# Transformer stack of attention, pooling and convolution mixers with convolutional gated feed-forwards

A Trainium2 kernel in raw Bass, and a series of changes to it. Each change is traced through the code, then its result is given.

Five engines run separate instruction streams ordered only by counting semaphores. At startup the tensor engine transposes input rows from `xrow` and parameter rows from `prow` through PSUM banks, and the vector engine copies them into `x` and `pvec`, counted by `init_turn` and `init_out`. Weight chunks arrive in two `wraw` slots; the scalar engine makes the high part `whi`, the vector engine the low part `wlo`, and `mm3` multiplies high and low parts in three matmuls. Each half layer normalises `x` with `norm`, splits the scaled result into `hh` and `hl`, runs its products through eight PSUM banks, and drains them under `squared` and `drained`. `keep_warm` matmuls write `bank(5)` only to keep the tensor engine busy.

## The inputs

The reference program's inputs, by name, type and shape:

~~~text
x: float32 [1, 512, 1024]
norm_mix_pre: float32 [2, 1024]
norm_mix_post: float32 [2, 1024]
norm_ffn_pre: float32 [2, 1024]
norm_ffn_post: float32 [2, 1024]
w_in: float32 [2, 1024, 5888]
b_gate: float32 [2, 3072]
qk_norm_q: float32 [2, 64]
qk_norm_k: float32 [2, 64]
w_pool: float32 [2, 4, 128, 128]
pool_scale: float32 [2, 512]
rpb: float32 [2, 8, 15, 31]
w_branch: float32 [2, 3, 512, 1024]
w_out: float32 [2, 1024, 1024]
w_up: float32 [2, 1024, 5632]
conv_w: float32 [2, 3, 5632]
conv_b: float32 [2, 5632]
w_down: float32 [2, 2816, 1024]
mix_pre_g_2: float32 [2, 1024]
mix_post_g_2: float32 [2, 1024]
ffn_pre_g_2: float32 [2, 1024]
ffn_post_g_2: float32 [2, 1024]
cm_w_in_2: float32 [1, 1024, 2048]
cm_b_in_2: float32 [1, 2048]
cm_dw_2: float32 [1, 31, 1024]
cm_dw_b_2: float32 [1, 1024]
cm_ln_g_2: float32 [1, 1024]
cm_ln_b_2: float32 [1, 1024]
cm_w_out_2: float32 [1, 1024, 1024]
cm_b_out_2: float32 [1, 1024]
kv_norm_g_2: float32 [1024]
w_kv_2: float32 [1024, 6144]
w_q_2: float32 [1, 1024, 3072]
w_o_2: float32 [1, 1024, 1024]
ffn_w_in_2: float32 [2, 1024, 5632]
ffn_dw_2: float32 [2, 3, 5632]
ffn_dw_b_2: float32 [2, 5632]
ffn_w_out_2: float32 [2, 2816, 1024]
~~~

## The kernel

This version passes the check below. Parts that the changes do not touch are left out, as marked.

~~~python
from contextlib import ExitStack
import numpy as np
import concourse.bass as bass
from concourse import mybir
F32 = mybir.dt.float32
F32R = mybir.dt.float32r
ALU = mybir.AluOpType
ACT = mybir.ActivationFunctionType
AX = mybir.AxisListType
P = 128
T = 512
D = 1024
KT = D // P
D_IN = 5888
FF = 2816
FT = FF // P
EPS = 1e-6
NEG = -1e30
CH = 2048
CW = CH // KT
POOL_WINDOWS = (2, 4, 8, 16)
PAD = 8
TAPS = 31
PE_TAPS = 10
GRID = 64
NA_COLS = 16
RPB_PAD = 64
E2C = 14 * GRID
SD = 128 ** -0.5
QA, KA, VA, PU, QC, KC, VC, GL = 0, 512, 640, 768, 1280, 1792, 2304, 2816
PLAN = []
# ... lines 32 to 35 left out
FIRST, DRAINS = {}, {}
# ... lines 37 to 41 left out
CHUNKS = _c
ROWS = {}
# ... lines 44 to 51 left out
ROWS_ALL = _r
ROW_TILES = -(-ROWS_ALL // P)
STEPS = {"C0": 0, "A0": 32, "C1": 64, "A1": 96, "D": 128}
POOL_STEPS = (16, 20, 24, 28)
SLOTS = 3
PAIRS = {"C0": 0, "A0": 4, "C1": 8, "A1": 12, "D": 16}
NORMS = ["pre0"]
# ... lines 59 to 62 left out
NORM = {n: i for i, n in enumerate(NORMS)}
SQUARES = {n: 8 * i for i, n in enumerate(n for n in NORMS if n != "ln_mean")}
SPLITS = ["pre0", "mg0", "pre1", "pre2", "mg1", "pre3", "pre4", "ln", "pre5", "pre6", "hq", "y", "pre7"]
SPLIT = {n: 8 * i for i, n in enumerate(SPLITS)}
SCALED = {n: 8 * i for i, n in enumerate(n for n in SPLITS if n[0] in "ph")}
def host_constants():
# ... lines 69 to 83 left out
    cmask = np.tile(np.where(inside, 0, NEG).astype(np.float32)[::-1], (2, 1))
# ... lines 85 to 88 left out
    edge = np.tile(edge.reshape(1, -1), (P, 1))
# ... lines 90 to 96 left out
class Chain:
    def __init__(self, eng, sem):
        self.eng, self.sem, self.n, self.shift = eng, sem, 0, 0
    def mark(self, ins):
        ins.then_inc(self.sem, 1)
        self.n += 1
        return self.n
    def wait(self, value):
        self.eng.wait_ge(self.sem, value + self.shift)
    def link(self, ins):
        self.wait(self.mark(ins))
def build(nc, A, out):
    with ExitStack() as ctx:
        def sb(name, cols, dt=F32, stack=ctx):
            return stack.enter_context(nc.sbuf_tensor("t_" + name, [P, cols], dt))
        def sem(name):
            return ctx.enter_context(nc.semaphore(name))
        wraw = [sb(f"wraw{s}", CH) for s in range(2)]
        whi = [sb(f"whi{s}", CH, F32R) for s in range(2)]
        wlo = [sb(f"wlo{s}", CH, F32R) for s in range(2)]
        x = sb("x", KT * T)
        base = sb("base", 5 * P)
        pvec = sb("pvec", ROW_TILES * P)
        scratch = sb("scratch", 3 * T)
        small = sb("small", 32)
        ident, headm, meanm, rotm, swapm = (base[:, i * P:(i + 1) * P] for i in range(5))
        tmp = [scratch[:, 0:T], scratch[:, T:2 * T]]
        std = scratch[:, 2 * T:3 * T]
        roots, rroots = small[:, 20:24], small[:, 24:28]
        epsc = small[:, 31:32]
        with ExitStack() as s:
            hh, hl = sb("hh", KT * T, F32R, s), sb("hl", KT * T, F32R, s)
        hbufs = ctx.enter_context(ExitStack())
        mix, sq = sb("mix", KT * T, stack=hbufs), sb("sq", KT * T, stack=hbufs)
        with ExitStack() as s:
            prow, xrow = sb("prow", ROW_TILES * P, stack=s), sb("xrow", 4 * D, stack=s)
        with ExitStack() as s:
            yh, yl = sb("yh", 12 * T, F32R, s), sb("yl", 12 * T, F32R, s)
# ... lines 135 to 152 left out
        with ExitStack() as s:
            uh, ul = sb("uh", KT * T, F32R, s), sb("ul", KT * T, F32R, s)
            UW = T + TAPS - 1
# ... lines 156 to 163 left out
        ps = ctx.enter_context(nc.psum_tensor("ps", [P, 8 * T], F32))
        def bank(b, n=1):
            return ps[:, b * T:(b + n) * T]
# ... lines 167 to 190 left out
        def col(name, i=0):
            if isinstance(i, int):
                return pvec[:, ROWS[name][0] + i:ROWS[name][0] + i + 1]
            return pvec[:, bass.ds(i + ROWS[name][0], 1)]
        def tile(buf, t, n=1):
            if isinstance(t, int):
                return buf[:, t * T:(t + n) * T]
            return buf[:, bass.ds(t * T, n * T)]
        def MEAN_BANK(name):
            return 7 if name[:4] == "post" else 6
        def permuted(ap):
            return ap.rearrange("p (l b) -> p b l", b=4)
        def by4(ap):
            return ap.rearrange("p (b l) -> p b l", b=4)
        def out_bank(f, j):
            return 4 if f < 2 and j == 0 else 2 * (j % 2)
        def backward(ap):
            return by4(ap)[:, :, ::-1]
        D_ORDER = [(kD, vD, qD), (kD, vD, qD), (kD, qD, vD)]
        FFN = [("w_up", "w_down", 0, "conv_w", "conv_b"), ("w_up", "w_down", 1, "conv_w", "conv_b"),
               ("ffn_w_in_2", "ffn_w_out_2", 0, "ffn_dw_2", "ffn_dw_b_2"),
               ("ffn_w_in_2", "ffn_w_out_2", 1, "ffn_dw_2", "ffn_dw_b_2")]
        POST = [("norm_mix_post", 0), ("norm_ffn_post", 0), ("norm_mix_post", 1), ("norm_ffn_post", 1),
                ("mix_post_g_2", 0), ("ffn_post_g_2", 0), ("mix_post_g_2", 1), ("ffn_post_g_2", 1)]
        PRE = [("norm_mix_pre", 0), ("norm_ffn_pre", 0), ("norm_mix_pre", 1), ("norm_ffn_pre", 1),
# ... lines 216 to 237 left out
        def steps_of(kind):
            if kind[0] == "D":
                return [(m, b) for m in range(2) for b in range(4)]
            return [(2 * hp + s, b) for hp in range(4) for s in range(2) for b in range(4)]
# ... lines 242 to 266 left out
            def at(c, i=None, per=0):
                if i is None:
                    return c, c % 2, c // 2
                return i * per + c, c % 2, i * (per // 2) + c // 2
            def rows(w, l):
                return w[l].rearrange("(k p) n -> p k n", p=P)
# ... lines 273 to 321 left out
        def _(pool):
            ch = Chain(pool, pool_self)
            gp = nc.gpsimd
            def tables_in(pairs, wait):
                for buf, name in pairs:
                    pool.dma_start(buf, A[name]).then_inc(tables, 16)
            nt = [0]
            def const(buf, src):
                pool.dma_start(buf, src).then_inc(tables, 16)
                nt[0] += 16
                return nt[0]
# ... lines 333 to 347 left out
            for l in range(2):
# ... lines 349 to 372 left out
                W = T + 2 * PAD
# ... lines 374 to 377 left out
                for g, w in enumerate(POOL_WINDOWS):
# ... lines 379 to 399 left out
                    ch.link(gp.tensor_scalar(mean, mean, 1.0 / w, None, ALU.mult))
                    gp.tensor_tensor(u[:, PAD:PAD + T], mean, u[:, PAD:PAD + T], ALU.subtract).then_inc(pooled, 1)
                for name in (f"post{2 * l}", f"pre{2 * l + 1}", f"post{2 * l + 1}", f"pre{2 * l + 2}"):
                    add_squares(name)
# ... lines 404 to 411 left out
        def _(act):
            ch = Chain(act, act_self)
            sc = nc.scalar
            def hi(c, i=None, per=0):
                cc, slot = (c, c % 2) if i is None else (i * per + c, c % 2)
                act.wait_ge(w_used, cc + 1)
                if isinstance(cc, int) and cc + 2 >= CHUNKS:
                    return
                act.wait_ge(w_loaded[slot], (cc // 2 + 2) * 16 if i is None else i * (per * 8) + (c // 2 + 2) * 16)
                sc.activation(whi[slot][:, :], wraw[slot][:, :], ACT.Copy).then_inc(w_hi, 1)
            def split_hi(name, src, dst, ready, n=KT):
                for t in range(n):
                    ready(t)
                    sc.activation(dst(t), src(t), ACT.Copy).then_inc(h_hi, 1)
            def root(name):
                m = NORM[name]
                if m == 0:
                    act.wait_ge(pool_self, 1)
                sc.activation(small[:, 19:20], epsc, ACT.Sqrt)
                act.wait_ge(summed, m + 1)
                sc.activation(roots, bank(MEAN_BANK(name))[:, 0:4], ACT.Sqrt, bias=epsc).then_inc(rooted, 1)
            def h_split(name, dsth, view=lambda a: a):
                for t in range(KT):
                    act.wait_ge(h_tmp, SCALED[name] + t + 1)
                    sc.activation(tile(dsth, t), tmp[t % 2], ACT.Copy).then_inc(h_hi, 1)
            def squares_of_x(name):
                for t in range(KT):
                    if name == "pre0":
                        act.wait_ge(init_out, t + 1)
                    else:
                        act.wait_ge(x_new, KT * (int(name[3:]) - 1) + t + 1)
                    sc.activation(tile(sq, t), tile(x, t), ACT.Square).then_inc(squared, 1)
            def pre(h, second=None):
                name = f"pre{h}"
                squares_of_x(name)
                for c in range(2 if h == 0 else 0):
                    act.wait_ge(w_loaded[c], 16)
                    sc.activation(whi[c][:, :], wraw[c][:, :], ACT.Copy).then_inc(w_hi, 1)
                root(name)
                h_split(name, hh)
                if second:
                    h_split("hq", qh)
            def attention(kind, n0, count, width, pbuf, from_psum, extra):
                for n in range(count + 3):
                    if n < count:
                        s = (n0 + n) % SLOTS
                        act.wait_ge(maxed, n0 + n + 1)
                        if n >= SLOTS:
                            act.wait_ge(turned, n0 + n - SLOTS + 1)
                        q = (n0 + n) % 4
                        src = from_psum((n0 + n) % 2) if from_psum else pbuf[:, s * width:(s + 1) * width]
                        sc.activation(pbuf[:, s * width:(s + 1) * width], src, ACT.Exp, bias=small[:, q:q + 1],
                                      scale={"A": 0.125, "C": 1.0, "D": SD}[kind],
                                      accum_out=small[:, 8 + q:9 + q]).then_inc(probs, 1)
                    if n in extra:
                        extra[n]()
                    if 1 <= n <= count:
                        m = n0 + n - 1
                        act.wait_ge(turned, m + 1)
                        if n >= 3:
                            act.wait_ge(weighted, m - 1)
                        src = bank(4, 2)[:, 0:768] if kind == "D" else bank(2 + m % 2)
                        sc.activation(scratch[:, (m % 2) * width:(m % 2) * width + width], src,
                                      ACT.Copy).then_inc(pt_ready, 1)
                    if kind != "D" and n >= 10 and (n - 10) % 8 == 0:
                        y_round(n0, (n - 10) // 8, 8 if kind == "C" else 0)
            def y_round(n0, hp, t0):
                act.wait_ge(weighted, n0 + 8 * hp + 8)
                src, dst = bank(4 + hp % 2), tile(yh, t0 + hp)
                if t0:
                    src, dst = backward(src), by4(dst)
                sc.activation(dst, src, ACT.Copy).then_inc(y_hi, 1)
            def out_rows(f, extra_bias=None, view=lambda a: a):
                c = FIRST[f"out{f}"]
                for j in range(4):
                    if j < 3:
                        hi(c + j)
                    for m in range(2):
                        t = 2 * j + m
                        if j == 3:
                            act.wait_ge(*((tile_done, 7 * f + 1) if m == 0 else (w_used, c + 4)))
                        b = {"bias": col(extra_bias, t)} if extra_bias else {}
                        sc.activation(view(tile(sq, t)), by4(bank(out_bank(f, j) + m)) if f == 3 else bank(out_bank(f, j) + m),
                                      ACT.Square, **b).then_inc(squared, 1)
                root(f"post{2 * f}")
                hi(c + 3)
            def ffn(f):
                fn = ACT.Gelu_apprx_tanh if f < 2 else ACT.Silu
                _, _, l, cw, cb = FFN[f]
                centre = 1 if f < 2 else 2
                c = FIRST[f"up{f}"]
                m0 = FT * f
                with act.Fori(0, FT // 2) as i:
                    for s, acc in enumerate((accv, accg)):
                        hi(c + s, i, 2)
                        for m in range(2):
                            if s == 0:
                                act.wait_ge(mid_lo, i * 2 + (m0 + m + 1))
                            r = i * 2 + (s * FT + m)
                            sc.activation(tile(acc, m), bank(2 * s + m), ACT.Identity,
                                          bias=col(cb, r + 2 * FT * l),
                                          scale=col(cw, r + 2 * FT * (3 * l + centre))).then_inc(affine, 1)
                    for m in range(2):
                        act.wait_ge(conv_done, i * 4 + (4 + 2 * m0 + 2 + m + 1))
                        sc.activation(tile(accg, m), tile(accg, m), fn).then_inc(acted, 1)
                    for m in range(2):
                        act.wait_ge(product, i * 2 + (m0 + m + 1))
                        sc.activation(tile(midh, i * 2 + m), tile(accv, m), ACT.Copy).then_inc(mid_hi, 1)
                c = FIRST[f"down{f}"]
                for half in range(2):
                    for j in range(5):
                        hi(c + 6 * half + j)
                    for t in range(4):
                        act.wait_ge(*((tile_done, 7 * f + 3 * half + t + 2) if t < 3 else (w_used, c + 6 * half + 6)))
                        sc.activation(tile(sq, 4 * half + t), bank(4 * (1 - half) + t), ACT.Square).then_inc(squared, 1)
                    if half == 0:
                        hi(c + 5)
                root(f"post{2 * f + 1}")
                hi(c + 11)
            for dst, src in param_loads[1::2]:
                act.dma_start(dst, src).then_inc(init_in[1], 16)
            pre(0)
            for l in range(2):
                c = FIRST[f"c_qkv{l}"]
                for j in range(5):
                    hi(c + j)
                attention("C", STEPS[f"C{l}"], 32, T, pC, None, {1: lambda c=c: hi(c + 5)})
                c = FIRST[f"a_qkv{l}"]
                for j in range(3):
                    hi(c + j)
                    for m in range(2 if j < 2 else 1):
                        t = 5 * l + 2 * j + m
                        if t >= 2:
                            act.wait_ge(head_sum, t - 1)
                        sc.activation(tmp[t % 2], bank(2 * (j % 2) + m), ACT.Square).then_inc(head_sq, 1)
                    for m in range(2 if j < 2 else 1):
                        t = 5 * l + 2 * j + m
                        act.wait_ge(head_sum, t + 1)
                        if t >= 1:
                            act.wait_ge(head_scaled, t)
                        sc.activation(std, bank(6), ACT.Sqrt, bias=epsc).then_inc(head_std, 1)
                c = FIRST[f"pu{l}"]
                W = T + 2 * PAD
                for j in range(2):
                    hi(c + j)
                    sc.activation(pu[:, 2 * j * W:2 * (j + 1) * W].rearrange("p (m w) -> p m w", m=2)[:, :, PAD:PAD + T],
                                  bank(2 * ((j + 1) % 2), 2).rearrange("p (m w) -> p m w", m=2), ACT.Copy).then_inc(pu_in, 1)
                def pooled_hi(g, l=l):
                    act.wait_ge(pool_out, 4 * l + g + 1)
                    sc.activation(tile(yh, 4 + g), bank(6 + g % 2), ACT.Copy, scale=col("pool_scale", 4 * l + g)).then_inc(pool_hi, 1)
                attention("A", STEPS[f"A{l}"], 32, T, pA, lambda s: bank(s),
                          {n + 1: lambda g=g: pooled_hi(g) for g, n in enumerate(POOL_STEPS)})
                c = FIRST[f"merge{l}"]
                d = DRAINS[f"merge{l}"]
                def gate(n, g, j, c=c, d=d):
                    hi(c + 3 * g + j, n, 6)
                    act.wait_ge(drained, n * 6 + (2 + d + 3 * g + j + 1))
                    sc.activation(tile(gates, 2 * j, 2), tile(gates, 2 * j, 2), ACT.Sigmoid).then_inc(gate_sig, 1)
# ... lines 570 to 601 left out
            for j in range(4):
                hi(c + 2 * j)
                hi(c + 2 * j + 1)
                for m in range(2):
                    act.wait_ge(drained, 2 + DRAINS["cm_in"] + 2 * j)
                    sc.activation(tmp[m], bank(2 * ((c + 1) % 2) + m), ACT.Sigmoid, bias=col("cm_b_in_2", 8 + 2 * j + m)).then_inc(u_sig, 1)
                tap_diagonals(j)
            for t in range(KT):
                act.wait_ge(centred, t + 1)
                sc.activation(tile(sq, t), tile(vb, t), ACT.Square).then_inc(squared, 1)
            root("ln_var")
            for t in range(KT):
                act.wait_ge(ln_scaled, t + 1)
                ch.link(sc.activation(tile(vb, t), tile(vb, t), ACT.Silu, scale=col("cm_ln_g_2", t), bias=col("cm_ln_b_2", t)))
                sc.activation(tile(uh, t), tile(vb, t), ACT.Copy).then_inc(h_hi, 1)
            out_rows(2, "cm_b_out_2")
            pre(5)
# ... lines 619 to 622 left out
                for j in range(8):
                    hi(c + 9 * hp + j)
                attention("D", STEPS["D"] + 8 * hp, 8, 768, pD, None, {1: lambda c=c + 9 * hp + 8: hi(c)})
            for t in range(KT):
                act.wait_ge(y_lo, PAIRS["D"] + t + 1)
                sc.activation(tile(qh, t), tile(yD, t), ACT.Copy).then_inc(h_hi, 1)
            out_rows(3, view=permuted)
            pre(7)
            ffn(3)
            for n in range(6):
                half, b = divmod(n, 4)
                act.wait_ge(init_turn, 11 + n + 1)
                sc.activation(xrow[:, b * D + half * T:b * D + (half + 1) * T], bank(b if half == 0 else 4 + b),
                              ACT.Copy).then_inc(out_copied, 1)
        @block.vector
        def _(dve):
            ch = Chain(dve, dve_self)
            v = nc.vector
            def lo(c, i=None, per=0):
                cc, slot = (c, c % 2) if i is None else (i * per + c, c % 2)
                dve.wait_ge(w_used, cc + 1)
                if isinstance(cc, int) and cc + 2 >= CHUNKS:
                    return
                dve.wait_ge(w_hi, cc + 3)
                v.tensor_tensor(wlo[slot][:, :], wraw[slot][:, :], whi[slot][:, :].bitcast(F32), ALU.subtract).then_inc(w_lo, 1)
            def split_lo(name, src, dsth, dstl, t0=0, t1=KT):
                for t in range(t0, t1):
                    dve.wait_ge(h_hi, SPLIT[name] + t + 1)
                    v.tensor_tensor(tile(dstl, t), tile(src, t), tile(dsth, t).bitcast(F32), ALU.subtract).then_inc(h_lo, 1)
            def rstd(name):
                n = SQUARES[name] // 8 + 1
                dve.wait_ge(rooted, n)
                ch.link(v.reciprocal(rroots, roots))
                for b in range(4):
                    ins = v.tensor_scalar(std[:, b * P:(b + 1) * P], ident, rroots[:, b:b + 1], float(D), ALU.mult, ALU.mult)
                ins.then_inc(diagonal, 1)
                dve.wait_ge(spread, n)
                return bank(MEAN_BANK(name))
            def post(h):
                rs = rstd(f"post{h}")
                name, l = POST[h]
                for t in range(KT + 1):
                    if t < KT:
                        if t >= 2:
                            dve.wait_ge(x_new, KT * h + t - 1)
                        v.scalar_tensor_tensor(out=tmp[t % 2], in0=tile(mix, t), scalar=col(name, KT * l + t), in1=rs,
                                               op0=ALU.mult, op1=ALU.mult).then_inc(x_tmp, 1)
                    if t:
                        dve.wait_ge(x_tmp, KT * h + t)
                        v.tensor_tensor(tile(x, t - 1), tile(x, t - 1), tmp[(t - 1) % 2], ALU.add).then_inc(x_new, 1)
            def h_split(name, gain, l, rs, dsth, dstl, permute):
                for t in range(KT + 1):
                    if t < KT:
                        if t >= 2 or name == "hq":
                            dve.wait_ge(h_lo, SPLIT[name] + t - 1)
                        a, r, o = tile(x, t), rs, tmp[t % 2]
                        if permute:
                            a, r, o = permuted(a), permuted(r), by4(o)
                        v.scalar_tensor_tensor(out=o, in0=a, scalar=col(gain, KT * l + t), in1=r,
                                               op0=ALU.mult, op1=ALU.mult).then_inc(h_tmp, 1)
                    if t >= 1:
                        dve.wait_ge(h_hi, SPLIT[name] + t)
                        v.tensor_tensor(tile(dstl, t - 1), tmp[(t - 1) % 2], tile(dsth, t - 1).bitcast(F32),
                                        ALU.subtract).then_inc(h_lo, 1)
            def pre(h):
                rs = rstd(f"pre{h}")
                h_split(f"pre{h}", *PRE[h], rs, hh, hl, h == 6)
                if h == 6:
                    h_split("hq", "mix_pre_g_2", 1, rs, qh, ql, True)
            def attention(kind, n0, count, width, pbuf, scores_in, pair_out, extra):
                per = 4 if kind == "D" else 8
                def divide(g):
                    q, s = g % 4, g % SLOTS
                    dve.wait_ge(probs, g + 1)
                    ch.link(v.reciprocal(small[:, 12 + q:13 + q], small[:, 8 + q:9 + q]))
                    p = pbuf[:, s * width:s * width + width]
                    v.tensor_scalar(p, p, small[:, 12 + q:13 + q], None, ALU.mult).then_inc(scaled, 1)
                for n in range(count + 4):
                    if n < count:
                        g, q, s = n0 + n, (n0 + n) % 4, (n0 + n) % SLOTS
                        dve.wait_ge(scored, g + 1)
                        m = ch.mark(scores_in(n, s, q))
                        ch.wait(m)
                        v.tensor_scalar(small[:, q:q + 1], small[:, 4 + q:5 + q], {"A": -0.125, "C": -1.0, "D": -SD}[kind],
                                        None, ALU.mult).then_inc(maxed, 1)
                    if 1 <= n < count + 1 and not (n == 2 and 1 in extra):
                        divide(n0 + n - 1)
                    if n == 1 and n in extra:
                        divide(n0 + 1)
                    if n in extra:
                        extra[n]()
                    if n >= per + 3 and (n - 3) % per == 0:
                        pair_out((n - 3) // per - 1)
            def y_rest(kind, l, t0):
                def rest(hp):
                    dve.wait_ge(y_hi, PAIRS[f"{kind}{l}"] + hp + 1)
                    src, h, dst = bank(4 + hp % 2), tile(yh, t0 + hp).bitcast(F32), tile(yl, t0 + hp)
                    if t0:
                        src, h, dst = backward(src), by4(h), by4(dst)
                    v.tensor_tensor(dst, src, h, ALU.subtract).then_inc(y_lo, 1)
                return rest
            def ffn(f):
                c = FIRST[f"up{f}"]
                m0 = FT * f
                _, _, l, cw, cb = FFN[f]
                taps = [(0, (1, T), (0, T - 1)), (2, (0, T - 1), (1, T))] if f < 2 else \
                       [(1, (1, T), (0, T - 1)), (0, (2, T), (0, T - 2))]
                per = 4
                with dve.Fori(0, FT // 2) as i:
                    start = ch.n
                    ch.shift = i * per
                    for s, acc in enumerate((accv, accg)):
                        lo(c + s, i, 2)
                        first = []
                        for n, (k, (o0, o1), (i0, i1)) in enumerate(taps):
                            for m in range(2):
                                r = i * 2 + (s * FT + m + 2 * FT * (3 * l + k))
                                if n == 0:
                                    dve.wait_ge(affine, i * 4 + (2 * m0 + 2 * s + m + 1))
                                else:
                                    ch.wait(first[m])
                                ins = v.scalar_tensor_tensor(
                                    out=tile(acc, m)[:, o0:o1], in0=bank(2 * s + m)[:, i0:i1], scalar=col(cw, r),
                                    in1=tile(acc, m)[:, o0:o1], op0=ALU.mult, op1=ALU.add)
                                if n == 0:
                                    first.append(ch.mark(ins))
                                else:
                                    ins.then_inc(conv_done, 1)
                    for m in range(2):
                        dve.wait_ge(acted, i * 2 + (m0 + m + 1))
                        v.tensor_tensor(tile(accv, m), tile(accg, m), tile(accv, m), ALU.mult).then_inc(product, 1)
                    for m in range(2):
                        dve.wait_ge(mid_hi, i * 2 + (m0 + m + 1))
                        v.tensor_tensor(tile(midl, i * 2 + m), tile(accv, m), tile(midh, i * 2 + m).bitcast(F32),
                                        ALU.subtract).then_inc(mid_lo, 1)
                    assert ch.n - start == per
                ch.shift = 0
                ch.n += per * (FT // 2 - 1)
                c = FIRST[f"down{f}"]
                for half in range(2):
                    for j in range(5):
                        lo(c + 6 * half + j)
                    if half == 0:
                        lo(c + 5)
                    for t in range(4):
                        dve.wait_ge(squared, SQUARES[f"post{2 * f + 1}"] + 4 * half + t + 1)
                        ins = v.tensor_copy(tile(mix, 4 * half + t), bank(4 * (1 - half) + t))
                    ins.then_inc(drained, 6)
                post(2 * f + 1)
                lo(c + 11)
            def out_rows(f):
                c = FIRST[f"out{f}"]
                for j in range(4):
                    if j < 3:
                        lo(c + j)
                    for m in range(2):
                        t, b = 2 * j + m, bank(out_bank(f, j) + m)
                        dve.wait_ge(squared, SQUARES[f"post{2 * f}"] + t + 1)
                        if f == 2:
                            ins = v.tensor_scalar(tile(mix, t), b, col("cm_b_out_2", t), None, ALU.add)
                        elif f == 3:
                            ins = v.tensor_copy(permuted(tile(mix, t)), by4(b))
                        else:
                            ins = v.tensor_copy(tile(mix, t), b)
                    ins.then_inc(drained, 1)
                post(2 * f)
                lo(c + 3)
            v.memset(small[:, 16:17], 0.0).then_inc(drained, 2)
            v.memset(small[:, 17:18], 0.0).then_inc(conv_done, 4)
            v.memset(small[:, 18:19], 0.0).then_inc(mid_lo, 2)
            for t in range(KT):
                dve.wait_ge(init_turn, t + 1)
                v.tensor_copy(tile(x, t), bank(t % 4)).then_inc(init_out, 1)
            for r in range(3):
                n = min(4 * P, ROWS_ALL - 4 * r * P)
                dve.wait_ge(init_turn, KT + r + 1)
                v.tensor_copy(pvec[:, 4 * r * P:4 * r * P + n], bank((4, 0, 7)[r])[:, 0:n]).then_inc(init_out, 1)
            dve.wait_ge(init_out, KT + 3)
            for c in range(2):
                dve.wait_ge(w_hi, c + 1)
                v.tensor_tensor(wlo[c][:, :], wraw[c][:, :], whi[c][:, :].bitcast(F32), ALU.subtract).then_inc(w_lo, 1)
            pre(0)
            for l in range(2):
                c = FIRST[f"c_qkv{l}"]
                def qkv_out(j, c=c):
                    lo(c + j)
                    src = bank(2 * ((c + j) % 2) if j < 4 else (6, 4)[j - 4], 2)
                    if j < 2:
                        ins = v.tensor_scalar(tile(qC, 2 * j, 2).rearrange("p (b q) -> p b q", q=P),
                                              src.rearrange("p (b q) -> p b q", q=P)[:, :, ::-1], 0.125, None, ALU.mult)
                    elif j < 4:
# ... lines 814 to 820 left out
                def scores_c(n, s, q, l=l):
# ... lines 822 to 824 left out
                    if n >= SLOTS:
                        dve.wait_ge(turned, STEPS[f"C{l}"] + n - SLOTS + 1)
                    off = (h % 2) * E2C + (6 - 2 * b) * GRID
                    return v.tensor_tensor_reduce(pC[:, s * T:(s + 1) * T], bank(n % 2), e2[hp % 2][:, off:off + T], 1.0,
                                                  2 * NEG, ALU.add, ALU.max, small[:, 4 + q:5 + q])
                attention("C", STEPS[f"C{l}"], 32, T, pC, scores_c, y_rest("C", l, 8), {1: lambda f=qkv_out: f(5)})
                def rotate(t):
# ... lines 832 to 837 left out
                    ch.link(v.tensor_tensor(dst, dst, rope[:, 0:T], ALU.mult))
                    v.tensor_tensor(dst, dst, o, ALU.add).then_inc(qk_ready, 1)
                c = FIRST[f"a_qkv{l}"]
                for j in range(3):
# ... lines 842 to 872 left out
                def scores_a(n, s, q):
                    return v.tensor_reduce(small[:, 4 + q:5 + q], bank(n % 2), AX.X, ALU.max)
                def pooled_lo(g, l=l):
                    dve.wait_ge(pool_hi, 4 * l + g + 1)
                    v.scalar_tensor_tensor(out=tile(yl, 4 + g), in0=bank(6 + g % 2), scalar=col("pool_scale", 4 * l + g),
                                           in1=tile(yh, 4 + g).bitcast(F32), op0=ALU.mult, op1=ALU.subtract).then_inc(pool_lo, 1)
# ... lines 879 to 1001 left out
                def head_out(m, n0=n0, hp=hp):
                    dve.wait_ge(weighted, n0 + 4 * m + 4)
                    v.tensor_copy(tile(yD, 2 * hp + m), bank(6 + m)).then_inc(y_lo, 1)
# ... lines 1005 to 1015 left out
        def _(pe):
            te = nc.tensor
            def mm3(out, wh, wl, xh, xl, first, last):
                te.matmul(out, wh, xh, start=first, stop=False)
                te.matmul(out, wh, xl, start=False, stop=False)
                return te.matmul(out, wl, xh, start=False, stop=last)
            def start(c, i=None, per=0, d=None):
                if i is None:
                    pe.wait_ge(w_lo, c + 1)
                    pe.wait_ge(drained, d + 1)
                else:
                    pe.wait_ge(w_lo, i * per + (c + 1))
                    pe.wait_ge(drained, i * per + (d + 1))
            def rows_out(c, bufs, split, bank0=None, tiles=2, signal=None):
                s = c % 2
                b0 = 2 * s if bank0 is None else bank0
                order = ([(m, k) for m in range(tiles) for k in range(KT)] if split is None else
                         [(m, k) for k in range(KT) for m in range(tiles)])
                for m, k in order:
                    if split is not None and m == 0:
                        pe.wait_ge(h_lo, SPLIT[split] + k + 1)
                    wh, wl = (w[s][:, k * CW + m * P:k * CW + (m + 1) * P] for w in (whi, wlo))
                    ins = mm3(bank(b0 + m), wh, wl, tile(bufs[0], k), tile(bufs[1], k), k == 0, k == KT - 1)
                    if signal and m == 0 and k == KT - 1:
                        ins.then_inc(signal, 1)
                return ins
            def tokens_out(c, bufs, c0, n, at, halfway=None):
# ... lines 1043 to 1053 left out
                return ins
            def keep_warm(n=1):
                for _ in range(n):
                    te.matmul(bank(5), meanm, base[:, 0:T], start=True, stop=True)
            def norm(name, wait=None):
                n, b0 = SQUARES[name] // 8, MEAN_BANK(name)
                for t in (0, KT - 1):
                    pe.wait_ge(*((squared, SQUARES[name] + KT) if t else (sq_added, n + 1)))
                    for b in range(4):
                        at = t * T + b * P
                        ins = te.matmul(bank(b0)[:, b:b + 1], sq[:, at:at + P], meanm[:, 0:1], start=t == b == 0,
                                        stop=t > 0 and b == 3)
                ins.then_inc(summed, 1)
                keep_warm(1)
                pe.wait_ge(diagonal, n + 1)
                te.matmul(bank(b0), meanm, std, start=True, stop=True).then_inc(spread, 1)
            def out_product(f, bufs, split):
                c, d = FIRST[f"out{f}"], DRAINS[f"out{f}"]
                for j in range(4):
                    start(c + j, d=d + j)
                    rows_out(c + j, bufs, split if j == 0 else None, bank0=out_bank(f, j),
                             signal=tile_done if j == 3 else None).then_inc(w_used, 1)
                for t in range(6, KT):
                    pe.wait_ge(squared, SQUARES[f"post{2 * f}"] + t + 1)
                    keep_warm()
                norm(f"post{2 * f}")
            def pre(h):
                for t in range(KT):
                    if h:
                        pe.wait_ge(squared, SQUARES[f"pre{h}"] + t + 1)
                        keep_warm()
                norm(f"pre{h}")
            def ffn(f):
                c, m0 = FIRST[f"up{f}"], FT * f
                pe.wait_ge(drained, 2 + DRAINS[f"up{f}"])
                with pe.Fori(0, FT // 2) as i:
                    for s in range(2):
                        pe.wait_ge(w_lo, i * 2 + (c + s + 1))
                        pe.wait_ge(conv_done, i * 4 + (2 * m0 + 2 * s + 2))
                        rows_out(c + s, (hh, hl), None if s else f"pre{2 * f + 1}", bank0=2 * s).then_inc(w_used, 1)
                c = FIRST[f"down{f}"]
                for half in range(2):
                    if half:
                        pe.wait_ge(conv_done, 4 + 2 * m0 + 2 * FT)
                    for j in range(6):
                        cc = c + 6 * half + j
                        pe.wait_ge(w_lo, cc + 1)
                        ks = range(min(4, FT - 4 * j))
                        if half == 0:
                            order = [(k, t) for k in ks for t in range(4)]
                        else:
                            order = [(k, t) for t in range(4) for k in ks]
                        if half == 0 and j == 5:
                            for k in ks:
                                pe.wait_ge(mid_lo, 2 + m0 + 4 * j + k + 1)
                            order = [(k, t) for t in range(4) for k in ks]
                        for k, t in order:
                            n, at = 4 * j + k, k * 512 + t * P
                            if half == 0 and t == 0:
                                pe.wait_ge(mid_lo, 2 + m0 + n + 1)
                            ins = mm3(bank(4 * (1 - half) + t), whi[cc % 2][:, at:at + P], wlo[cc % 2][:, at:at + P],
                                      tile(midh, n), tile(midl, n), n == 0, n == FT - 1)
                            if n == FT - 1 and t < 3:
                                ins.then_inc(tile_done, 1)
                        ins.then_inc(w_used, 1)
                        if half == 1 and j == 1:
                            pe.wait_ge(drained, 2 + DRAINS[f"down{f}"] + 6)
                for t in range(4, KT):
                    pe.wait_ge(squared, SQUARES[f"post{2 * f + 1}"] + t + 1)
                    keep_warm()
                norm(f"post{2 * f + 1}")
            def attention(kind, n0, count, scores, pbuf, weigh, v_drained=None, behind=None, extra={}):
                blocks, width = (6, 768) if kind == "D" else (4, T)
                for n in range(count + 1):
                    if n < count:
                        g = n0 + n
                        pe.wait_ge(probs if kind == "A" else maxed, g + 1)
                        if n + 2 < count:
                            scores(n + 2, g + 2)
                        pe.wait_ge(scaled, g + 1)
                        back = 1 if kind == "D" else 2
                        if n >= back:
                            pe.wait_ge(pt_ready, g - back + 1)
                        o = bank(4, 2) if kind == "D" else bank(2 + g % 2)
                        for j in range(blocks):
                            at = (g % SLOTS) * width + j * P
                            ins = te.transpose(o[:, j * P:(j + 1) * P], pbuf[:, at:at + P], ident)
                        ins.then_inc(turned, 1)
                    if n in extra:
                        extra[n]()
                    if n == count and behind:
                        behind()
                    if n == 1 and v_drained:
                        pe.wait_ge(drained, v_drained)
                    if n:
                        pe.wait_ge(pt_ready, n0 + n)
                        weigh(n - 1, n0 + n - 1)
            def weigh_pair(kind, l, vbuf):
# ... lines 1152 to 1162 left out
            pe.wait_ge(tables, 16 * 5)
            for t in range(KT):
                if t >= 4:
                    pe.wait_ge(init_out, t - 3)
                for b in range(4):
                    ins = te.transpose(bank(t % 4)[:, b * P:(b + 1) * P], xrow[:, b * D + t * P:b * D + (t + 1) * P], ident)
                ins.then_inc(init_turn, 1)
            for i in range(2):
                pe.wait_ge(init_in[i], 16 * len(param_loads[i::2]))
            pe.wait_ge(init_out, 5)
            for r in range(3):
                for j in range(min(4, ROW_TILES - 4 * r)):
                    n = 4 * r + j
                    k = min(P, ROWS_ALL - n * P)
                    ins = te.transpose(bank((4, 0, 7)[r])[:, j * P:j * P + k], prow[0:k, n * P:(n + 1) * P], ident[0:k, 0:k])
                ins.then_inc(init_turn, 1)
            pre(0)
            for l in range(2):
                c, d = FIRST[f"c_qkv{l}"], DRAINS[f"c_qkv{l}"]
                for j in range(5):
                    start(c + j, d=d + j)
                    if j == 0:
                        pe.wait_ge(drained, 2 + d)
                    if j < 4:
# ... lines 1187 to 1199 left out
                def first_a(c=FIRST[f"a_qkv{l}"], d=DRAINS[f"a_qkv{l}"]):
                    start(c, d=d)
                    rows_out(c, (hh, hl), None, bank0=0).then_inc(w_used, 1)
                attention("C", STEPS[f"C{l}"], 32, scores_c, pC, weigh_pair("C", l, vC), v_drained=2 + d + 6, behind=first_a)
                def head_mean(t, l=l):
                    n = 5 * l + t
                    pe.wait_ge(head_sq, n + 1)
                    if t:
                        pe.wait_ge(head_std, n)
                    te.matmul(bank(6), headm, tmp[n % 2], start=True, stop=True).then_inc(head_sum, 1)
                def rotate(t, l=l):
                    n = 5 * l + t
# ... lines 1212 to 1249 left out
                def pooled_out(g, l=l):
                    W = T + 2 * PAD
# ... lines 1252 to 1337 left out
                    def at(buf, i):
                        return buf[:, (2 * i + m) * T + b * P:(2 * i + m) * T + (b + 1) * P]
# ... lines 1340 to 1352 left out
                def first_scores(hp=hp, scores=scores_d):
                    pe.wait_ge(drained, 2 + d + 9 * hp + 8)
                    for n in range(2):
                        scores(n, STEPS["D"] + 8 * hp + n)
# ... lines 1357 to 1375 left out
def kernel(**inputs):
# ... lines 1377 to 1385 left out
    for n, a in arrays.items():
        maps[f"in_{n}_dram"] = a
        aps[n] = nc.dram_tensor(f"in_{n}_dram", a.shape, _mybir.dt.from_np(a.dtype), kind="ExternalInput").ap()
    out = nc.dram_tensor("out_0_dram", (1, T, D), F32, kind="ExternalOutput").ap()
# ... lines 1390 to 1393 left out
~~~

## The check

Each version is built for the chip and then run in the instruction-level simulator with its race detector on. The run must end, and the outputs must be finite and agree with the reference within bounds. A version can fail by a data race (a PSUM bank conflict among them), a semaphore race, a deadlock, NaN or inf, wrong values, a read of memory that it has not written, or a refusal by the build. The simulator fills memory that was never written with NaN and refuses most reads of bytes that still belong to an earlier tile.

## Change 1, to the kernel above

~~~diff
--- before.py
+++ after.py
@@ -444,9 +444,6 @@
             def pre(h, second=None):
                 name = f"pre{h}"
                 squares_of_x(name)
-                for c in range(2 if h == 0 else 0):
-                    act.wait_ge(w_loaded[c], 16)
-                    sc.activation(whi[c][:, :], wraw[c][:, :], ACT.Copy).then_inc(w_hi, 1)
                 root(name)
                 h_split(name, hh)
                 if second:
@@ -530,6 +527,9 @@
                 hi(c + 11)
             for dst, src in param_loads[1::2]:
                 act.dma_start(dst, src).then_inc(init_in[1], 16)
+            for c in range(2):
+                act.wait_ge(w_loaded[c], 16)
+                sc.activation(whi[c][:, :], wraw[c][:, :], ACT.Copy).then_inc(w_hi, 1)
             pre(0)
             for l in range(2):
                 c = FIRST[f"c_qkv{l}"]
@@ -629,11 +629,6 @@
             out_rows(3, view=permuted)
             pre(7)
             ffn(3)
-            for n in range(6):
-                half, b = divmod(n, 4)
-                act.wait_ge(init_turn, 11 + n + 1)
-                sc.activation(xrow[:, b * D + half * T:b * D + (half + 1) * T], bank(b if half == 0 else 4 + b),
-                              ACT.Copy).then_inc(out_copied, 1)
         @block.vector
         def _(dve):
             ch = Chain(dve, dve_self)
@@ -790,17 +785,16 @@
             v.memset(small[:, 16:17], 0.0).then_inc(drained, 2)
             v.memset(small[:, 17:18], 0.0).then_inc(conv_done, 4)
             v.memset(small[:, 18:19], 0.0).then_inc(mid_lo, 2)
-            for t in range(KT):
-                dve.wait_ge(init_turn, t + 1)
-                v.tensor_copy(tile(x, t), bank(t % 4)).then_inc(init_out, 1)
-            for r in range(3):
-                n = min(4 * P, ROWS_ALL - 4 * r * P)
-                dve.wait_ge(init_turn, KT + r + 1)
-                v.tensor_copy(pvec[:, 4 * r * P:4 * r * P + n], bank((4, 0, 7)[r])[:, 0:n]).then_inc(init_out, 1)
-            dve.wait_ge(init_out, KT + 3)
             for c in range(2):
                 dve.wait_ge(w_hi, c + 1)
                 v.tensor_tensor(wlo[c][:, :], wraw[c][:, :], whi[c][:, :].bitcast(F32), ALU.subtract).then_inc(w_lo, 1)
+            for r in range(3):
+                n = min(4 * P, ROWS_ALL - 4 * r * P)
+                dve.wait_ge(init_turn, r + 1)
+                v.tensor_copy(pvec[:, 4 * r * P:4 * r * P + n], bank(r)[:, 0:n]).then_inc(init_out, 1)
+            for t in range(KT):
+                dve.wait_ge(init_turn, 3 + t + 1)
+                v.tensor_copy(tile(x, t), bank(3 + t % 3)).then_inc(init_out, 1)
             pre(0)
             for l in range(2):
                 c = FIRST[f"c_qkv{l}"]
~~~

The first two weight splits move ahead of `pre(0)`, the vector engine's startup copies take `pvec` before `x` from renumbered banks, and the scalar engine's six closing `xrow` copies are removed. Two things are to be checked: whether every wait on `out_copied` is still met with `xrow` fully written, and whether each startup copy's `init_turn` count and bank match the tensor engine's transposes.

The six removed activations after `ffn(3)` wrote `xrow` from banks 0 to 3 (`half` 0) and 4 and 5 (`half` 1), each adding 1 to `out_copied`. The diff puts no other copy or increment in their place. That is a fault, but it stands at the end of the scalar engine's program, and the startup comes first.

The tensor engine is unchanged: `x` tiles go to `bank(t % 4)` for `init_turn` 1 to 8, `prow` rows to banks 4, 0 and 7 for 9 to 11. The vector engine now waits for 1, 2 and 3 and copies banks 0, 1 and 2, which hold `x` tiles, into `pvec`. The first of these copies raises `init_out` to 1.

The scalar engine has finished its weight splits, since the vector engine waited for `w_hi` 2. In `squares_of_x("pre0")` it waits for `init_out` 1 and squares `tile(x, 0)`. The writer of that tile is the vector engine's fourth startup copy, queued behind two more `pvec` copies. The square reads `x` before anything has written it.

Verdict: it reads memory that it has not written, or goes out of bounds.

Result: the version read memory that it had not written, or went out of bounds.

~~~text
RuntimeError: Attempt to read data for sbuf tensor t_x (id: 12) accessed memory that's uninitialized
~~~

## Change 2, to the kernel above

~~~diff
--- before.py
+++ after.py
@@ -122,6 +122,7 @@
         ident, headm, meanm, rotm, swapm = (base[:, i * P:(i + 1) * P] for i in range(5))
         tmp = [scratch[:, 0:T], scratch[:, T:2 * T]]
         std = scratch[:, 2 * T:3 * T]
+        trio = [tmp[0], tmp[1], std]
         roots, rroots = small[:, 20:24], small[:, 24:28]
         epsc = small[:, 31:32]
         with ExitStack() as s:
@@ -433,7 +434,7 @@
             def h_split(name, dsth, view=lambda a: a):
                 for t in range(KT):
                     act.wait_ge(h_tmp, SCALED[name] + t + 1)
-                    sc.activation(tile(dsth, t), tmp[t % 2], ACT.Copy).then_inc(h_hi, 1)
+                    sc.activation(tile(dsth, t), trio[t % 3], ACT.Copy).then_inc(h_hi, 1)
             def squares_of_x(name):
                 for t in range(KT):
                     if name == "pre0":
@@ -663,13 +664,13 @@
                 name, l = POST[h]
                 for t in range(KT + 1):
                     if t < KT:
-                        if t >= 2:
-                            dve.wait_ge(x_new, KT * h + t - 1)
-                        v.scalar_tensor_tensor(out=tmp[t % 2], in0=tile(mix, t), scalar=col(name, KT * l + t), in1=rs,
+                        if t >= 3:
+                            dve.wait_ge(x_new, KT * h + t - 2)
+                        v.scalar_tensor_tensor(out=trio[t % 3], in0=tile(mix, t), scalar=col(name, KT * l + t), in1=rs,
                                                op0=ALU.mult, op1=ALU.mult).then_inc(x_tmp, 1)
                     if t:
                         dve.wait_ge(x_tmp, KT * h + t)
-                        v.tensor_tensor(tile(x, t - 1), tile(x, t - 1), tmp[(t - 1) % 2], ALU.add).then_inc(x_new, 1)
+                        v.tensor_tensor(tile(x, t - 1), tile(x, t - 1), trio[(t - 1) % 3], ALU.add).then_inc(x_new, 1)
             def h_split(name, gain, l, rs, dsth, dstl, permute):
                 for t in range(KT + 1):
                     if t < KT:
@@ -691,12 +692,6 @@
                     h_split("hq", "mix_pre_g_2", 1, rs, qh, ql, True)
             def attention(kind, n0, count, width, pbuf, scores_in, pair_out, extra):
                 per = 4 if kind == "D" else 8
-                def divide(g):
-                    q, s = g % 4, g % SLOTS
-                    dve.wait_ge(probs, g + 1)
-                    ch.link(v.reciprocal(small[:, 12 + q:13 + q], small[:, 8 + q:9 + q]))
-                    p = pbuf[:, s * width:s * width + width]
-                    v.tensor_scalar(p, p, small[:, 12 + q:13 + q], None, ALU.mult).then_inc(scaled, 1)
                 for n in range(count + 4):
                     if n < count:
                         g, q, s = n0 + n, (n0 + n) % 4, (n0 + n) % SLOTS
@@ -705,10 +700,13 @@
                         ch.wait(m)
                         v.tensor_scalar(small[:, q:q + 1], small[:, 4 + q:5 + q], {"A": -0.125, "C": -1.0, "D": -SD}[kind],
                                         None, ALU.mult).then_inc(maxed, 1)
-                    if 1 <= n < count + 1 and not (n == 2 and 1 in extra):
-                        divide(n0 + n - 1)
-                    if n == 1 and n in extra:
-                        divide(n0 + 1)
+                    if 1 <= n < count + 1:
+                        g = n0 + n - 1
+                        q = g % 4
+                        dve.wait_ge(probs, g + 1)
+                        ch.link(v.reciprocal(small[:, 12 + q:13 + q], small[:, 8 + q:9 + q]))
+                        p = pbuf[:, (g % SLOTS) * width:(g % SLOTS) * width + width]
+                        v.tensor_scalar(p, p, small[:, 12 + q:13 + q], None, ALU.mult).then_inc(scaled, 1)
                     if n in extra:
                         extra[n]()
                     if n >= per + 3 and (n - 3) % per == 0:
@@ -760,10 +758,8 @@
                 ch.n += per * (FT // 2 - 1)
                 c = FIRST[f"down{f}"]
                 for half in range(2):
-                    for j in range(5):
+                    for j in range(6):
                         lo(c + 6 * half + j)
-                    if half == 0:
-                        lo(c + 5)
                     for t in range(4):
                         dve.wait_ge(squared, SQUARES[f"post{2 * f + 1}"] + 4 * half + t + 1)
                         ins = v.tensor_copy(tile(mix, 4 * half + t), bank(4 * (1 - half) + t))
@@ -1067,19 +1063,18 @@
                 keep_warm(1)
                 pe.wait_ge(diagonal, n + 1)
                 te.matmul(bank(b0), meanm, std, start=True, stop=True).then_inc(spread, 1)
+                keep_warm(2)
             def out_product(f, bufs, split):
                 c, d = FIRST[f"out{f}"], DRAINS[f"out{f}"]
                 for j in range(4):
                     start(c + j, d=d + j)
                     rows_out(c + j, bufs, split if j == 0 else None, bank0=out_bank(f, j),
                              signal=tile_done if j == 3 else None).then_inc(w_used, 1)
-                for t in range(6, KT):
-                    pe.wait_ge(squared, SQUARES[f"post{2 * f}"] + t + 1)
-                    keep_warm()
+                keep_warm()
                 norm(f"post{2 * f}")
             def pre(h):
                 for t in range(KT):
-                    if h:
+                    if h and t < KT - 1:
                         pe.wait_ge(squared, SQUARES[f"pre{h}"] + t + 1)
                         keep_warm()
                 norm(f"pre{h}")
@@ -1118,9 +1113,7 @@
                         ins.then_inc(w_used, 1)
                         if half == 1 and j == 1:
                             pe.wait_ge(drained, 2 + DRAINS[f"down{f}"] + 6)
-                for t in range(4, KT):
-                    pe.wait_ge(squared, SQUARES[f"post{2 * f + 1}"] + t + 1)
-                    keep_warm()
+                keep_warm()
                 norm(f"post{2 * f + 1}")
             def attention(kind, n0, count, scores, pbuf, weigh, v_drained=None, behind=None, extra={}):
                 blocks, width = (6, 768) if kind == "D" else (4, T)
~~~

A third buffer, `std`, joins `tmp` as `trio` in `post` and the scalar engine's `h_split`, `divide` is folded into the `attention` loop, and the `keep_warm` calls change. Two things are to be checked: whether the scalar engine's `h_split` reads the buffer the vector engine's `h_split` wrote for each tile, and whether `attention` can reach every `scaled` increment with `extra[1]()` ahead of the second division.

The vector engine's `h_split`, left alone by the diff, writes tile t to `tmp[t % 2]`. The scalar engine's `h_split` now reads `trio[t % 3]`. Tiles 0 and 1 agree. Tile 2 is written to `tmp[0]` and read from `std`; tile 3 is written to `tmp[1]` and read from `tmp[0]`.

In `pre(0)` the vector engine writes tile 4 to `tmp[0]` once `h_lo` is 3, the subtraction of tile 2, which itself waited for `h_hi` 3. The scalar engine's read of `tmp[0]` for tile 3 waits for `h_tmp` 4 and raises `h_hi` to 4. Nothing orders that read before the write of tile 4, so `scratch` is raced on.

In `attention` the second division needs `scored` for step 2, whose scores the tensor engine issues in step 0, and `probs` for step 1, whose `maxed` precedes `extra[1]()`. Neither needs that division. A second fault is in `ffn`: with `half` 1, `lo(c + 11)` runs in the loop and again after `post`, one `w_lo` too many. Both loops start after `pre(0)`.

Verdict: it fails with a data race.

Result: the version failed with a data race.

~~~text
RaceCondition: Single-core race (core 0)
WRITE(t_scratch) without proper synchronization with prior op READ(t_scratch) which is Activation instruction #35, but this WRITE is only synchronized with Activation instructions through #34.
Prior Instruction I-1123 : ACT Activation wait:S[h_tmp]>=4 out=[dt.float32r@t_hh_set+1536:[[4096, 128], [1, 512]]] in=[dt.float32@t_scratch_set:[[1536, 128], [1, 512]], 0, 1, 0] func=ActivationFunctionType.Copy  update:S[h_hi]++1
[cut]
~~~

## Change 3, to the kernel above

~~~diff
--- before.py
+++ after.py
@@ -444,9 +444,6 @@
             def pre(h, second=None):
                 name = f"pre{h}"
                 squares_of_x(name)
-                for c in range(2 if h == 0 else 0):
-                    act.wait_ge(w_loaded[c], 16)
-                    sc.activation(whi[c][:, :], wraw[c][:, :], ACT.Copy).then_inc(w_hi, 1)
                 root(name)
                 h_split(name, hh)
                 if second:
@@ -530,6 +527,9 @@
                 hi(c + 11)
             for dst, src in param_loads[1::2]:
                 act.dma_start(dst, src).then_inc(init_in[1], 16)
+            for c in range(2):
+                act.wait_ge(w_loaded[c], 16)
+                sc.activation(whi[c][:, :], wraw[c][:, :], ACT.Copy).then_inc(w_hi, 1)
             pre(0)
             for l in range(2):
                 c = FIRST[f"c_qkv{l}"]
@@ -790,6 +790,9 @@
             v.memset(small[:, 16:17], 0.0).then_inc(drained, 2)
             v.memset(small[:, 17:18], 0.0).then_inc(conv_done, 4)
             v.memset(small[:, 18:19], 0.0).then_inc(mid_lo, 2)
+            for c in range(2):
+                dve.wait_ge(w_hi, c + 1)
+                v.tensor_tensor(wlo[c][:, :], wraw[c][:, :], whi[c][:, :].bitcast(F32), ALU.subtract).then_inc(w_lo, 1)
             for t in range(KT):
                 dve.wait_ge(init_turn, t + 1)
                 v.tensor_copy(tile(x, t), bank(t % 4)).then_inc(init_out, 1)
@@ -798,9 +801,6 @@
                 dve.wait_ge(init_turn, KT + r + 1)
                 v.tensor_copy(pvec[:, 4 * r * P:4 * r * P + n], bank((4, 0, 7)[r])[:, 0:n]).then_inc(init_out, 1)
             dve.wait_ge(init_out, KT + 3)
-            for c in range(2):
-                dve.wait_ge(w_hi, c + 1)
-                v.tensor_tensor(wlo[c][:, :], wraw[c][:, :], whi[c][:, :].bitcast(F32), ALU.subtract).then_inc(w_lo, 1)
             pre(0)
             for l in range(2):
                 c = FIRST[f"c_qkv{l}"]
@@ -1067,15 +1067,14 @@
                 keep_warm(1)
                 pe.wait_ge(diagonal, n + 1)
                 te.matmul(bank(b0), meanm, std, start=True, stop=True).then_inc(spread, 1)
+                keep_warm(2)
             def out_product(f, bufs, split):
                 c, d = FIRST[f"out{f}"], DRAINS[f"out{f}"]
                 for j in range(4):
                     start(c + j, d=d + j)
                     rows_out(c + j, bufs, split if j == 0 else None, bank0=out_bank(f, j),
                              signal=tile_done if j == 3 else None).then_inc(w_used, 1)
-                for t in range(6, KT):
-                    pe.wait_ge(squared, SQUARES[f"post{2 * f}"] + t + 1)
-                    keep_warm()
+                keep_warm()
                 norm(f"post{2 * f}")
             def pre(h):
                 for t in range(KT):
~~~

The first two weight splits move ahead of the startup copies, `norm` gains a trailing `keep_warm(2)`, and `out_product` makes one `keep_warm` call in place of two that waited on `squared`. Two things are to be checked: whether every read of `bank(5)` is finished before a `keep_warm` matmul overwrites it, and whether the waits on `w_loaded`, `w_hi` and `init_turn` can all be met in the new order.

In `out_product`, `keep_warm` follows the j = 3 `start`, which waits for `drained` at d + 4. Here d counts the drains before this product and the startup `memset` adds 2, so two of its drains are in, tiles 0 to 3. The copy of tile 3 waited for `squared` through tile 3. The Trainium skill's PSUM page calls the vector and scalar queues strict FIFO, so every earlier PSUM read of both is over, tile 1 in `bank(5)` for f < 2 included. Tiles 4 to 7 use banks 0 to 3. In `norm`, only bank 6 or 7 is written between `keep_warm(1)` and `keep_warm(2)`, so bank 5 gains nothing to read.

The scalar splits wait for `w_loaded` 16, one DMA per slot, and raise `w_hi` to 1 and 2, the counts that the vector subtractions await. Neither waits on a transpose. The first four `x` transposes need no `init_out`; the next four need 1 to 4, and the copies raise it to 8. The tensor engine's wait for 5 is met, and `init_turn` 9 to 11 follow.

Verdict: it passes the check.

Result: the version passed the check.

## Change 4, on top of change 3

~~~diff
--- before.py
+++ after.py
@@ -799,7 +799,7 @@
             for r in range(3):
                 n = min(4 * P, ROWS_ALL - 4 * r * P)
                 dve.wait_ge(init_turn, KT + r + 1)
-                v.tensor_copy(pvec[:, 4 * r * P:4 * r * P + n], bank((4, 0, 7)[r])[:, 0:n]).then_inc(init_out, 1)
+                v.tensor_copy(pvec[:, 4 * r * P:4 * r * P + n], bank((4, 5, 7)[r])[:, 0:n]).then_inc(init_out, 1)
             dve.wait_ge(init_out, KT + 3)
             pre(0)
             for l in range(2):
@@ -1067,14 +1067,15 @@
                 keep_warm(1)
                 pe.wait_ge(diagonal, n + 1)
                 te.matmul(bank(b0), meanm, std, start=True, stop=True).then_inc(spread, 1)
-                keep_warm(2)
             def out_product(f, bufs, split):
                 c, d = FIRST[f"out{f}"], DRAINS[f"out{f}"]
                 for j in range(4):
                     start(c + j, d=d + j)
                     rows_out(c + j, bufs, split if j == 0 else None, bank0=out_bank(f, j),
                              signal=tile_done if j == 3 else None).then_inc(w_used, 1)
-                keep_warm()
+                for t in range(6, KT):
+                    pe.wait_ge(squared, SQUARES[f"post{2 * f}"] + t + 1)
+                    keep_warm()
                 norm(f"post{2 * f}")
             def pre(h):
                 for t in range(KT):
@@ -1168,12 +1169,11 @@
                 ins.then_inc(init_turn, 1)
             for i in range(2):
                 pe.wait_ge(init_in[i], 16 * len(param_loads[i::2]))
-            pe.wait_ge(init_out, 5)
             for r in range(3):
                 for j in range(min(4, ROW_TILES - 4 * r)):
                     n = 4 * r + j
                     k = min(P, ROWS_ALL - n * P)
-                    ins = te.transpose(bank((4, 0, 7)[r])[:, j * P:j * P + k], prow[0:k, n * P:(n + 1) * P], ident[0:k, 0:k])
+                    ins = te.transpose(bank((4, 5, 7)[r])[:, j * P:j * P + k], prow[0:k, n * P:(n + 1) * P], ident[0:k, 0:k])
                 ins.then_inc(init_turn, 1)
             pre(0)
             for l in range(2):
~~~

The second group of `pvec` rows goes through bank 5 instead of bank 0 on both engines, the tensor engine's wait on `init_out` is dropped, and the earlier `keep_warm` placement returns. Two things are to be checked: whether banks 4, 5 and 7 are free when the `prow` transposes write them, and whether the `pvec` copy from `bank(5)` is ordered before the `keep_warm` matmul in `norm("pre0")`.

The `x` transposes write `bank(t % 4)`, banks 0 to 3. The `prow` transposes now write 4, 5 and 7, which nothing earlier in the tensor engine's program writes. Those banks are free without a wait on `init_out`, and the vector copies name the same three banks behind `init_turn` 9, 10 and 11.

The r = 1 copy reads `bank(5)` and raises `init_out` to 10. The tensor engine's remaining startup waits on it are those of the `x` loop, `t - 3`, at most 4. In `norm("pre0")` it waits for `sq_added` 1 and `squared` 8. The eighth square waited for `init_out` 8, the copy of `x` tile 7, and that copy precedes all `pvec` copies on the vector engine.

`keep_warm(1)` then writes the whole of `bank(5)`. It stands ahead of `pe.wait_ge(diagonal, n + 1)`, the first wait that takes in the `pvec` copies. Nothing orders the matmul behind the read. The Trainium skill's PSUM page says that two engines in one bank and quadrant collide without arbitration.

Verdict: it fails with a data race.

Result: the version failed with a data race.

~~~text
PsumBankConflict: PSUM bank conflict (core 0): PE WRITE(ps) and the earlier DVE READ(ps) both use PSUM bank 5, partitions 0-31, and nothing orders them: the earlier instruction is DVE instruction #15 and engine PE is only synchronized with DVE instructions through #13. Two engines may not access one 2048-byte PSUM bank within the same 32-partition quadrant at the same time, reads included and whether or not their bytes overlap (here partitions 0-127 on DVE and 0-127 on PE): the bank is one single-ported RAM per partition and the hardware does not arbitrate. On trn2 the NEFF runs to completion and NRT reports TRAINIUM_NC_ERROR_TYPE_PSUM_COLLISION (NRT_EXEC_COMPLETED_WITH_ERR, code 1004), a colliding read can return corrupted data and a colliding Activation or DVE write is mostly dropped; measured for every pairing of a PE write, an Activation read or write and a DVE read or write in one block, clean across quadrants and across banks. Order the two with a semaphore wait, or put them on different banks. (neuron-cc's scheduler fences such pairs, in a pass concourse does not run; Tile serializes the accesses to each PSUM bank.)
[cut]
~~~

## Change 5, on top of change 3

~~~diff
--- before.py
+++ after.py
@@ -1067,14 +1067,15 @@
                 keep_warm(1)
                 pe.wait_ge(diagonal, n + 1)
                 te.matmul(bank(b0), meanm, std, start=True, stop=True).then_inc(spread, 1)
-                keep_warm(2)
             def out_product(f, bufs, split):
                 c, d = FIRST[f"out{f}"], DRAINS[f"out{f}"]
                 for j in range(4):
                     start(c + j, d=d + j)
                     rows_out(c + j, bufs, split if j == 0 else None, bank0=out_bank(f, j),
                              signal=tile_done if j == 3 else None).then_inc(w_used, 1)
-                keep_warm()
+                for t in range(6, KT):
+                    pe.wait_ge(squared, SQUARES[f"post{2 * f}"] + t + 1)
+                    keep_warm()
                 norm(f"post{2 * f}")
             def pre(h):
                 for t in range(KT):
@@ -1168,7 +1169,6 @@
                 ins.then_inc(init_turn, 1)
             for i in range(2):
                 pe.wait_ge(init_in[i], 16 * len(param_loads[i::2]))
-            pe.wait_ge(init_out, 5)
             for r in range(3):
                 for j in range(min(4, ROW_TILES - 4 * r)):
                     n = 4 * r + j
~~~

The tensor engine's wait on `init_out` before the `prow` transposes is removed, and the earlier `keep_warm` placement in `norm` and `out_product` returns. Two things are to be checked: whether the `keep_warm` matmuls in `out_product` write `bank(5)` only after its output tile has been read, and whether the `x` tile in `bank(0)` has been copied out before `prow` rows are transposed into that bank.

For f < 2, `out_bank(f, 0)` is 4, so tile 1 of the product lies in `bank(5)`. The scalar engine squares it, the vector engine copies it after that square, and the copy raises `drained`. `start` for j = 2 waits for `drained` at d + 3, of which the startup `memset` gives 2 and the earlier drains d, so this copy is finished. Each `keep_warm` then waits for `squared` through tile 6 and tile 7. Bank 5 has been read before it is overwritten.

In the startup, `x` tile 4 is transposed into `bank(0)`. The vector engine copies it behind `init_turn` 5 and raises `init_out` to 5. The tensor engine's last wait on `init_out` is now that of t = 7, for `t - 3`, or 4, which covers the copies of tiles 0 to 3 only. The waits on `init_in` concern parameter loads.

At r = 1 the `prow` transposes write `bank(0)` with nothing to hold them behind the copy of tile 4. The write and that read share the bank in every quadrant, a pair that the Trainium skill's PSUM page says the hardware does not arbitrate.

Verdict: it fails with a data race.

Result: the version failed with a data race.

~~~text
PsumBankConflict: PSUM bank conflict (core 0): PE WRITE(ps) and the earlier DVE READ(ps) both use PSUM bank 0, partitions 0-31, and nothing orders them: the earlier instruction is DVE instruction #10 and engine PE is only synchronized with DVE instructions through #9. Two engines may not access one 2048-byte PSUM bank within the same 32-partition quadrant at the same time, reads included and whether or not their bytes overlap (here partitions 0-127 on DVE and 0-127 on PE): the bank is one single-ported RAM per partition and the hardware does not arbitrate. On trn2 the NEFF runs to completion and NRT reports TRAINIUM_NC_ERROR_TYPE_PSUM_COLLISION (NRT_EXEC_COMPLETED_WITH_ERR, code 1004), a colliding read can return corrupted data and a colliding Activation or DVE write is mostly dropped; measured for every pairing of a PE write, an Activation read or write and a DVE read or write in one block, clean across quadrants and across banks. Order the two with a semaphore wait, or put them on different banks. (neuron-cc's scheduler fences such pairs, in a pass concourse does not run; Tile serializes the accesses to each PSUM bank.)
[cut]
~~~
